# A change to a kernel

A Trainium2 kernel in raw Bass. Each change is traced through the code before it is run; then its result is given, and at the end why.

## The inputs

From the reference program:

~~~python
D_MODEL = 1024
BATCH = 1
SEQ = 2048
DEPTH = 1
DEC_BATCH = 8
DEC_SEQ = 4
PAST_LEN = 512
PAGE_SIZE = 128
H_A = 4
DH_A = 64
DV_A = 2 * DH_A
W_A = H_A * DV_A
H_B = 8
DH_B = 64
W_B = H_B * DH_B
Q_BLOCK = 128
EPS = 1e-6
NEG_INF = -1e30
FORGET_BIAS = 3.0
_SIZES = (2 * H_A * DH_A, 2 * H_A * DH_A, W_A, W_A, W_B, W_B, W_B, H_B, W_B, D_MODEL, D_MODEL)
D_IN = sum(_SIZES)
kernel_name = 'diff_fox_gated_hybrid_step'
_drawn_inputs = setup_inputs
def setup_inputs(seed: int = 0) -> dict:
    key = jax.random.key(seed)
    ks = jax.random.split(key, 32)
    n_pages = PAST_LEN // PAGE_SIZE
    n_used = DEC_BATCH * n_pages
    n_pool = n_used + (n_used + 3) // 4
    def nrm(k, shape, s=1.0):
        return s * jax.random.normal(k, shape, jnp.float32)
    return {
        'x_prompt': nrm(ks[0], (BATCH, SEQ, D_MODEL)),
        'x_sample': nrm(ks[1], (DEC_BATCH, DEC_SEQ, D_MODEL)),
        'cache_a_k': nrm(ks[2], (DEPTH, n_pool, PAGE_SIZE, 2, H_A, DH_A)),
        'cache_a_v': nrm(ks[3], (DEPTH, n_pool, PAGE_SIZE, H_A, DV_A)),
        'cache_b_k': nrm(ks[4], (DEPTH, n_pool, PAGE_SIZE, H_B, DH_B)),
        'cache_b_v': nrm(ks[5], (DEPTH, n_pool, PAGE_SIZE, H_B, DH_B)),
        'cache_b_logf': jax.nn.log_sigmoid(FORGET_BIAS + nrm(ks[6], (DEPTH, n_pool, PAGE_SIZE, H_B))),
        'page_table': jax.random.permutation(ks[7], n_pool)[:n_used].reshape(DEC_BATCH, n_pages).astype(jnp.int32),
        'c_prompt': nrm(ks[8], (BATCH, D_MODEL)),
        'c_sample': nrm(ks[9], (DEC_BATCH, D_MODEL)),
        'w_ada': nrm(ks[10], (DEPTH, D_MODEL, 3 * D_MODEL), D_MODEL ** -0.5),
        'b_ada': nrm(ks[11], (DEPTH, 3 * D_MODEL), 0.1),
        'w_in': nrm(ks[12], (DEPTH, D_MODEL, D_IN), D_MODEL ** -0.5),
        'b_f': FORGET_BIAS + nrm(ks[13], (DEPTH, H_B), 0.5),
        'g_q_a': 1.0 + nrm(ks[14], (DEPTH, DH_A), 0.02),
        'g_k_a': 1.0 + nrm(ks[15], (DEPTH, DH_A), 0.02),
        'g_q_b': 1.0 + nrm(ks[16], (DEPTH, DH_B), 0.02),
        'g_k_b': 1.0 + nrm(ks[17], (DEPTH, DH_B), 0.02),
        'lambda_q1': nrm(ks[18], (DEPTH, DH_A), 0.1),
        'lambda_k1': nrm(ks[19], (DEPTH, DH_A), 0.1),
        'lambda_q2': nrm(ks[20], (DEPTH, DH_A), 0.1),
        'lambda_k2': nrm(ks[21], (DEPTH, DH_A), 0.1),
        'g_sub_a': 1.0 + nrm(ks[22], (DEPTH, DV_A), 0.02),
        'w_out_a': nrm(ks[23], (DEPTH, W_A, D_MODEL), W_A ** -0.5),
        'w_out_b': nrm(ks[24], (DEPTH, W_B, D_MODEL), W_B ** -0.5),
        'w_o': nrm(ks[25], (DEPTH, D_MODEL, D_MODEL), D_MODEL ** -0.5),
    }
def setup_inputs(seed=0):
    import zlib
    import numpy as np
    out = dict(_drawn_inputs(seed))
    spreads = {}
    factors = {'cache_b_logf': 4.401,
     'g_q_a': 8.0,
     'g_k_a': 3.031,
     'g_q_b': 8.0,
     'g_k_b': 2.83,
     'lambda_q2': 5.886,
     'lambda_k2': 4.073,
     'g_sub_a': 8.0}
    for name, (base, spread) in spreads.items():
        noise = np.random.default_rng([zlib.crc32(name.encode()), seed]).standard_normal(out[name].shape)
        drawn = base * np.exp(spread * noise) if base else spread * noise
        out[name] = __import__('jax').numpy.asarray(drawn.astype(out[name].dtype))
    for name, factor in factors.items():
        out[name] = (out[name] * factor).astype(out[name].dtype)
    return out
~~~

## The kernel

This version passes the check below. Parts that the changes do not touch are left out, as marked.

~~~python
from contextlib import ExitStack
import numpy as np
import concourse.bass as bass
from concourse import mybir
P = 128
F32 = mybir.dt.float32
F32R = mybir.dt.float32r
BF16 = mybir.dt.bfloat16
I32 = mybir.dt.int32
ALU = mybir.AluOpType
ACT = mybir.ActivationFunctionType
AX = mybir.AxisListType
# ... lines 13 to 18 left out
HA, HB, DH, DVA = 4, 8, 64, 128
# ... lines 20 to 23 left out
HALF = TILES // 2
GROUP = 4
# ... lines 26 to 34 left out
class Tally:
    def __init__(self, sem, base=0):
        self.sem, self.base, self.n = sem, base, 0
    def inc(self, ins):
        self.n += 1
        ins.then_inc(self.sem, 1)
    def wait(self, eng):
        eng.wait_ge(self.sem, self.base + self.n)
# ... lines 43 to 67 left out
    def sb(name, shape, dt=F32):
        return ctx.enter_context(nc.sbuf_tensor(f"{tag}_{name}", shape, dt))
# ... lines 70 to 84 left out
    sb, _, _ = tools(k, k.ctx, "keep")
# ... lines 86 to 103 left out
    k.neg_lam = sb("neg_lam", [P, 1])
# ... lines 105 to 111 left out
def constants(k):
    nc, t = k.nc, k.t
    with ExitStack() as ctx:
        sb, ps, sem = tools(k, ctx, "const")
# ... lines 116 to 120 left out
        steps = sem("steps")
        with nc.Block() as block:
            @block.sync
            def _(sp):
                for n, name in enumerate(("lambda_q1", "lambda_k1", "lambda_q2", "lambda_k2")):
                    sp.dma_start(lam_in[:, n, :], t[name].to_broadcast([P, DH])).then_inc(loaded, 16)
# ... lines 127 to 143 left out
            def _(dve):
# ... lines 145 to 148 left out
                step.wait(dve)
# ... lines 150 to 152 left out
                step.wait(dve)
# ... lines 154 to 158 left out
def modulation(k):
    nc, t = k.nc, k.t
    RING = 3
    NC = 3 * D // 512
    R = SR + 1
    with ExitStack() as ctx:
        sb, ps, sem = tools(k, ctx, "ada")
# ... lines 166 to 171 left out
        acc = ps("acc", [R, NC, 512])
# ... lines 173 to 177 left out
        with nc.Block() as block:
            @block.sync
            def _(sp):
# ... lines 181 to 183 left out
                for kt in range(KD):
# ... lines 185 to 187 left out
                    if kt == 1:
                        sp.dma_start(bias[:], t["b_ada"].to_broadcast([R, 3 * D])).then_inc(b_loaded, 16)
# ... lines 190 to 197 left out
            def _(dve):
                dve.wait_ge(sig_done, 1)
                nc.vector.tensor_tensor(c_silu[:], c_silu[:], c_in[:], ALU.mult).then_inc(silu_done, 1)
# ... lines 201 to 204 left out
                nc.vector.tensor_tensor(ada[:], acc[:].rearrange("p a b -> p (a b)"), bias[:], ALU.add).then_inc(ada_done, 1)
                dve.wait_ge(ada_done, 1)
                nc.vector.tensor_scalar(ada[:, D:2 * D], ada[:, D:2 * D], 1.0, None, ALU.add).then_inc(ada_done, 1)
# ... lines 208 to 229 left out
def normalise(k, half):
    nc, t = k.nc, k.t
    NG = HALF // GROUP
# ... lines 233 to 235 left out
    with ExitStack() as ctx:
        sb, ps, sem = tools(k, ctx, f"norm{half}")
# ... lines 238 to 247 left out
        with nc.Block() as block:
            @block.sync
            def _(sp):
                for g, pn, tn in groups:
                    if g >= 2:
                        sp.wait_ge(xn_done, g - 1)
                    src = x_v[half * NG + g] if tn == GROUP else xs_v
                    dst = x_in[0:pn, g % 2, :, :] if tn == GROUP else x_in[0:pn, g % 2, 0, :]
                    sp.dma_start(dst, src).then_inc(loaded[g % 2], 16)
# ... lines 257 to 262 left out
            def _(act):
                n = 0
                for g, pn, tn in groups:
# ... lines 266 to 274 left out
                    if tn == GROUP:
                        for kt in range(KD):
# ... lines 277 to 280 left out
                            src = ps_t[:, n % 4, :]
                            sc, sh = k.scaleT[:, kt, SR:SR + 1], k.shiftT[:, kt, SR:SR + 1]
                            nc.scalar.activation(hf[:, n % 2, :], src, ACT.Identity, scale=sc, bias=sh).then_inc(hf_done, 1)
                            nc.scalar.activation(hi, src, ACT.Identity, scale=sc, bias=sh).then_inc(hf_done, 1)
                            n += 1
            @block.vector
            def _(dve):
                n, m, seen = 0, 0, 0
                for g, pn, tn in groups:
                    seen += tn
                    dve.wait_ge(ss_done, seen)
                    nc.vector.tensor_scalar(rstd[0:pn, g % 2, 0:tn], ss[0:pn, g % 2, 0:tn], 1.0 / D, EPS, ALU.mult, ALU.add).then_inc(rstd_done, 1)
# ... lines 293 to 299 left out
                    for kt in range(KD):
# ... lines 301 to 304 left out
                        else:
                            dve.wait_ge(turned, n + 1)
                            nc.vector.tensor_tensor(hf[:, n % 2, 0:SR], ps_t[:, n % 4, 0:SR], k.scaleT[:, kt, 0:SR], ALU.mult).then_inc(hf_done, 1)
                            m += 1
                            dve.wait_ge(hf_done, m)
                            nc.vector.tensor_tensor(hf[:, n % 2, 0:SR], hf[:, n % 2, 0:SR], k.shiftT[:, kt, 0:SR], ALU.add).then_inc(hf_done, 1)
# ... lines 311 to 338 left out
def project(k, half):
    nc, t = k.nc, k.t
    T = HALF + half
    R = 4 if T % 2 == 0 else 3
# ... lines 343 to 366 left out
    for n, (_, _, kind, _) in enumerate(tiles):
# ... lines 368 to 371 left out
    with ExitStack() as ctx:
        sb, ps, sem = tools(k, ctx, f"proj{half}")
# ... lines 374 to 398 left out
        with nc.Block() as block:
# ... lines 400 to 406 left out
            def turned_high(act, n):
# ... lines 408 to 411 left out
                nc.scalar.activation(turned_parts[HI][:, i % 2, :, :], ps_t[:, turn_index[n] % 2, :, :],
                                     ACT.Copy).then_inc(t_hi_done, 1)
# ... lines 414 to 432 left out
            def _(sp):
                for s in range(R):
                    sp.sem_inc(stored[s], 16)
                sp.dma_start(wf_raw[:], w_in[:, C_F:C_F + HB].rearrange("(a p) n -> p a n", p=P)).then_inc(wf_loaded, 16)
                for n, name in enumerate(g_names):
                    sp.dma_start(gains[:, n, :], t[name].to_broadcast([P, DH])).then_inc(g_loaded, 16)
# ... lines 439 to 455 left out
                for n, (c, j, kind, b) in enumerate(tiles):
                    pn = rows_of(j)
                    src = out[0:pn, n % R, :]
                    if kind == "v":
                        sp.wait_ge(z_read, M0 + n + 1 + R)
                        sp.dma_start(out_rows("v_ab"[0:2] + "ab"[b], j), src).then_inc(stored[n % R], 16)
                    else:
                        sp.wait_ge(norm_done, dve_before[n])
                        if kind == "gate":
                            sp.dma_start(dram_rows(k.gates, j)[:, b * W:(b + 1) * W], src).then_inc(stored[n % R], 16)
                        elif kind == "k":
                            sp.dma_start(out_rows("k_" + "ab"[b], j), src).then_inc(stored[n % R], 16)
# ... lines 468 to 479 left out
            def _(act):
                act.sem_inc(z_read, R)
# ... lines 482 to 487 left out
                for n, (c, j, kind, b) in enumerate(tiles):
                    pn = rows_of(j)
                    src = z[0:pn, n % R, :]
                    act.wait_ge(z_done, M0 + n + 1)
                    if kind == "v":
# ... lines 493 to 497 left out
                        nc.scalar.activation(out[0:pn, n % R, :], src, ACT.Copy).then_inc(z_read, 1)
                    else:
                        if n >= 2 and dve_before[n - 2]:
                            act.wait_ge(norm_done, dve_before[n - 2])
                        nc.scalar.activation(z_sb[0:pn, n % 2, :], src, ACT.Copy)
                        func = ACT.Sigmoid if kind == "gate" else ACT.Square
                        nc.scalar.activation(sq[0:pn, n % 2, :], src, func).then_inc(z_read, 1)
# ... lines 505 to 509 left out
            def _(dve):
# ... lines 511 to 515 left out
                def split(c, par, kt):
                    dve.wait_ge(w_loaded[kt], 16 * (c + 1))
                    step.inc(nc.vector.tensor_copy(w_parts[HI][:, par, kt, :], w_raw[:, kt, :]))
                    step.wait(dve)
# ... lines 520 to 539 left out
                for n in (0, 2):
                    nc.vector.tensor_scalar(gains[:, n, :], gains[:, n, :], DH ** -0.5, None, ALU.mult)
                for n, (c, j, kind, b) in enumerate(tiles):
# ... lines 543 to 550 left out
                    if kind == "gate":
                        nc.vector.tensor_tensor(dst, zi, si, ALU.mult).then_inc(norm_done, 1)
                    elif kind != "v":
                        step.inc(nc.vector.reduce_sum(ss[0:pn, :], si.rearrange("p (u d) -> p u d", d=DH), AX.X))
                        step.wait(dve)
                        nc.vector.tensor_scalar(rstd[0:pn, :], ss[0:pn, :], 1.0 / DH, EPS, ALU.mult, ALU.add).then_inc(mean_done, 1)
# ... lines 557 to 562 left out
                    if kind in "qk":
                        z3 = zi.rearrange("p (u d) -> p u d", d=DH)
                        dve.wait_ge(rstd_done, turn_index[n] + 1)
                        step.inc(nc.vector.tensor_tensor(z3, z3, rstd[0:pn, :].unsqueeze(2).to_broadcast([pn, 8, DH]), ALU.mult))
                        step.wait(dve)
                        gain = gains[0:pn, 2 * b + (kind == "k"), :].unsqueeze(1).to_broadcast([pn, 8, DH])
                        nc.vector.tensor_tensor(dst.rearrange("p (u d) -> p u d", d=DH), z3, gain, ALU.mult).then_inc(norm_done, 1)
# ... lines 570 to 608 left out
def forget(k):
    nc, t = k.nc, k.t
    ALL = TILES + 1
    with ExitStack() as ctx:
        sb, ps, sem = tools(k, ctx, "forget")
# ... lines 614 to 621 left out
        before = sb("before", [P, HB, TILES])
# ... lines 623 to 628 left out
        loaded, made, filled, act_step, dve_step = (sem(n) for n in ("loaded", "made", "filled", "act_step", "dve_step"))
# ... lines 630 to 632 left out
        with nc.Block() as block:
            @block.gpsimd
            def _(pool):
# ... lines 636 to 641 left out
                nc.gpsimd.iota(group_pos[:], pattern=[[512, TILES // GROUP], [0, GROUP]], base=0,
                               channel_multiplier=0).then_inc(made, 1)
            @block.sync
            def _(sp):
                sp.dma_start(bf[:], t["b_f"].to_broadcast([P, HB])).then_inc(loaded, 16)
# ... lines 647 to 656 left out
            def _(act):
                step = Tally(act_step)
                act.wait_ge(x_done, 1)
                step.inc(nc.scalar.activation(ab[:], x[:], ACT.Abs))
                step.wait(act)
                step.inc(nc.scalar.activation(ab[:], ab[:], ACT.Exp, scale=-1.0))
                step.wait(act)
                step.inc(nc.scalar.activation(ab[:], ab[:], ACT.Ln, bias=1.0))
                act.wait_ge(turned, 1)
                nc.scalar.activation(rows_hi[:], ps_t[:, :, 0:P], ACT.Copy).then_inc(hi_done, 1)
            @block.vector
            def _(dve):
                step = Tally(dve_step)
                dve.wait_ge(loaded, 16)
                nc.vector.tensor_tensor(x[:], k.logf[:], bf[:].unsqueeze(1).to_broadcast([P, ALL, HB]), ALU.add).then_inc(x_done, 1)
                dve.wait_ge(act_step, 3)
                step.inc(nc.vector.tensor_scalar(x[:], x[:], 0.0, None, ALU.min))
                step.wait(dve)
                nc.vector.tensor_tensor(k.logf[:], x[:], ab[:], ALU.subtract).then_inc(logf_done, 1)
                dve.wait_ge(made, 1)
                for u in range(2 * HA):
                    slope = SLOPES[u % HA]
                    step.inc(nc.vector.tensor_scalar(bias[:, u, :], pos[:], slope, None, ALU.mult))
                    nc.vector.tensor_scalar(k.max_shift[:, u, :], group_pos[:], slope, None, ALU.mult)
                step.inc(nc.vector.memset(k.max_shift[:, 2 * HA:NU, :], 0.0))
                step.wait(dve)
                for u in range(2 * HA):
                    nc.vector.tensor_scalar(bias_c[:, u, :], bias[:, u, :], -SLOPES[u % HA] * (SEQ - 512), None, ALU.add)
# ... lines 685 to 687 left out
                for h in range(HB):
                    last = nc.vector.tensor_tensor_scan(incl[:, h, :], ones[:, 0:TILES], total[:, h, :], 0.0, ALU.mult, ALU.add)
                step.inc(last)
                step.wait(dve)
                step.inc(nc.vector.tensor_tensor(before[:], total, incl[:], ALU.subtract))
                step.wait(dve)
# ... lines 694 to 699 left out
            def _(pe):
                pe.wait_ge(made, 1)
# ... lines 702 to 710 left out
def maxima(k):
# ... lines 712 to 716 left out
    N = 2 * TILES
    with ExitStack() as ctx:
        sb, ps, sem = tools(k, ctx, "max")
# ... lines 720 to 730 left out
        with nc.Block() as block:
            @block.sync
            def _(sp):
                def load(u, s):
                    sp.dma_start(q[s][0:DH, :].bitcast(F32).unsqueeze(1), q_u[ds(u, 1)].rearrange("u d s -> d u s")).then_inc(loaded[s], 16)
                    sp.dma_start(kb[s][0:DH, :].bitcast(F32).unsqueeze(1), k_u[ds(u, 1)].rearrange("u d s -> d u s")).then_inc(loaded[s], 16)
                    sp.dma_start(kb[s][DH:A, :].bitcast(F32).unsqueeze(1), bias_u[ds(u, 1)].rearrange("u c s -> c u s")).then_inc(loaded[s], 16)
                for s in range(2):
                    load(s, s)
                with sp.Fori(1, NU // 2) as i:
                    for s in range(2):
                        sp.wait_ge(s_done, i * N + ((s + 1) * TILES - N))
# ... lines 743 to 748 left out
            def _(pool):
                nc.gpsimd.memset(ones[DH:A, :], 1.0).then_inc(ones_done, 1)
                cache_f = t["cache_b_logf"].rearrange("z n r h -> (z n) r h")
                pool.dma_start(k.pages[:], t["page_table"].rearrange("b n -> (b n)").unsqueeze(0)).then_inc(pages_in, 16)
# ... lines 753 to 759 left out
            def _(act):
                act.wait_ge(ones_done, 1)
                for s in range(2):
                    nc.scalar.activation(q[s][DH:A, :], ones[DH:A, :], ACT.Copy).then_inc(ones_done, 1)
                act.wait_ge(turned, 1)
                nc.scalar.activation(rows[HI][:], s_ps[:, 0, 0:2 * P].rearrange("p (g c) -> p g c", g=2), ACT.Copy).then_inc(hi_done, 1)
            @block.vector
            def _(dve):
                dve.sem_inc(max_done, 1)
                with dve.Fori(0, NU // 2) as i:
                    for n in range(N):
                        s, qt = n // TILES, n % TILES
                        dve.wait_ge(s_done, i * N + (n + 1))
# ... lines 773 to 779 left out
            def _(pe):
                pe.wait_ge(ones_done, 3)
                with pe.Fori(0, NU // 2) as i:
                    for n in range(N):
# ... lines 784 to 786 left out
                        pe.wait_ge(max_done, i * N + max(n, 1))
# ... lines 788 to 800 left out
def attention_a(k):
    nc, t = k.nc, k.t
    dv = DVA
    VW = 2 + 2 * dv
    LW = 2 + dv
    v_in = t["v_a_prompt"].rearrange("(t p) c -> p t c", p=P)
    o_out = k.o_a[0:SEQ].rearrange("(t p) c -> p t c", p=P)
    TURNS = HA
    unit = lambda ap: ap.rearrange("a (b d) s -> (a b) d s", b=2)
    q_hi, q_lo, k_hi, k_lo = (unit(x) for x in (k.q_hi, k.q_lo, k.k_hi, k.k_lo))
    nm_u = k.neg_max.rearrange("c (u t) p -> u c (t p)", t=TILES)
    NGR = TILES // GROUP
# ... lines 813 to 819 stand in the diff
        sb, ps, sem = tools(k, ctx, "att_a")
        q2 = [sb(f"q2_{s}", [P, SEQ], F32R) for s in range(2)]
        qm = [sb(f"qm_{s}", [AUG, SEQ], F32R) for s in range(2)]
        k2 = [sb(f"k2_{s}", [P, SEQ], F32R) for s in range(2)]
        km = [sb(f"km_{s}", [AUG, SEQ], F32R) for s in range(2)]
        ones = sb("ones", [P, SEQ // 2])
        zero = sb("zero", [P, TILES])
        bias = [sb(f"bias{s}", [P, TILES]) for s in range(2)]
        v_raw = [sb(f"v_raw{s}", [P, TILES, dv]) for s in range(2)]
        v = [sb(f"v{s}", [P, TILES, VW], F32R) for s in range(2)]
        pf = sb("pf", [P, PR, 512])
# ... lines 831 to 837 stand in the diff
        acc = ps("acc", [P, GROUP, 512])
        loaded = [sem("loaded0"), sem("loaded1")]
        ones_done, s_done, p_done, split_done, pv_done, v_done, dve_step, pool_step = (
            sem(n) for n in ("ones_done", "s_done", "p_done", "split_done", "pv_done", "v_done", "dve_step", "pool_step"))
        low_done, acc_read, o_done = sem("low_done"), sem("acc_read"), sem("o_done")
# ... lines 843 to 848 stand in the diff
                def load(i, s):
                    u = i + s * HA
                    row = lambda ap: ap[ds(u, 1)].rearrange("u d s -> d u s")
                    to = lambda tile, a, b: tile[a:b, :].bitcast(F32).unsqueeze(1)
                    for dst, src in ((to(q2[s], 0, DH), row(q_hi)), (to(q2[s], DH, P), row(q_lo)),
                                     (to(qm[s], 0, DH), row(q_hi)), (to(qm[s], DH, AUG), row(nm_u)),
                                     (to(k2[s], 0, DH), row(k_hi)), (to(k2[s], DH, P), row(k_hi)),
                                     (to(km[s], 0, DH), row(k_lo)),
                                     (bias[s][:].unsqueeze(1), row(k.bias_col)),
                                     (v_raw[s][:], v_in[:, :, ds(i * dv, dv)])):
                        sp.dma_start(dst, src).then_inc(loaded[s], 16)
                def store(i):
                    for g in range(NGR):
                        sp.wait_ge(o_done, i * NGR + (g + 1))
                        sp.dma_start(o_out[:, g * GROUP:(g + 1) * GROUP, ds(i * dv, dv)], o[:, g % 2, :, :]).then_inc(stored[g % 2], 16)
                for s in range(2):
                    sp.sem_inc(stored[s], 16)
                    load(0, s)
                with sp.Fori(1, TURNS) as i:
                    for s in range(2):
                        if s == 1:
                            store(i - 1)
                        sp.wait_ge(pv_done, i * N + ((s + 1) * NS - N))
                        load(i, s)
                store(TURNS - 1)
                for s in range(2):
                    sp.wait_ge(stored[s], 16 * TURNS * NGR // 2 + 16)
            @block.gpsimd
            def _(pool):
# ... lines 878 to 880 left out
                def split_v(i, s):
                    pool.wait_ge(loaded[s], i * LOADS + LOADS)
                    nc.gpsimd.tensor_tensor(v[s][:, :, 2:2 + dv], v_raw[s][:], zero[:].unsqueeze(2).to_broadcast([P, TILES, dv]),
                                            ALU.add).then_inc(pool_step, 1)
                    pool.wait_ge(pool_step, i * 2 + (s + 1))
                    nc.gpsimd.tensor_tensor(v[s][:, :, 2 + dv:VW], v_raw[s][:], v[s][:, :, 2:2 + dv].bitcast(F32),
# ... lines 887 to 890 left out
                    for s in range(2):
                        split_v(i, s)
            @block.scalar
            def _(act):
                act.wait_ge(ones_done, 1)
                for s in range(2):
                    for c in range(2):
                        nc.scalar.activation(km[s][DH:AUG, c * (SEQ // 2):(c + 1) * (SEQ // 2)], ones[DH:AUG, :], ACT.Copy)
# ... lines 899 to 909 stand in the diff
                        act.wait_ge(s_done, i * N + (n + 1))
                        if n >= PR:
                            act.wait_ge(split_done, i * N + (n - PR + 1))
                        w = 512 - P * max(0, kt - 4 * g)
# ... lines 914 to 946 stand in the diff
                        step.wait(dve)
                        nc.vector.tensor_tensor(o[:, g % 2, :, :], raw[:, G % 2, :, :], o0[:, g * GROUP:(g + 1) * GROUP, :],
                                                ALU.add).then_inc(o_done, 1)
                    for n, (s, g, kt) in enumerate(steps):
                        w = 512 - P * max(0, kt - 4 * g)
                        dve.wait_ge(p_done, i * N + (n + 1))
                        if n >= PR:
                            dve.wait_ge(pv_done, i * N + (n - PR + 1))
                        step.inc(nc.vector.tensor_copy(parts[HI][:, n % PR, 0:w], pf[:, n % PR, 0:w]))
# ... lines 956 to 963 stand in the diff
            def _(pe):
                pe.wait_ge(ones_done, 3)
                with pe.Fori(0, TURNS) as i:
                    def scores(n):
                        s, g, kt = steps[n]
                        off = P * max(0, kt - 4 * g)
                        w = 512 - off
                        qs, ks = slice(g * 512 + off, (g + 1) * 512), slice(kt * P, (kt + 1) * P)
                        if n % NS == 0:
                            pe.wait_ge(loaded[s], i * LOADS + LOADS)
                        if n >= 4:
                            pe.wait_ge(p_done, i * N + (n - 3))
# ... lines 976 to 980 left out
                        last.then_inc(s_done, 1)
                    for n in range(AHEAD):
                        scores(n)
                    for n, (s, g, kt) in enumerate(steps):
                        if n + AHEAD < N:
                            scores(n + AHEAD)
                        if n % NS == 0:
# ... lines 988 to 998 stand in the diff
                        last.then_inc(pv_done, 1)
def attention_b(k):
    nc, t = k.nc, k.t
    dv = DH
    VW = P + dv
    v_in = t["v_b_prompt"].rearrange("(t p) c -> p t c", p=P)
    o_out = k.o_b[0:SEQ].rearrange("(t p) c -> p t c", p=P)
    TURNS = HB // 2
    unit = lambda ap: ap.rearrange("a (b d) s -> (a b) d s", b=2)
    q_hi, q_lo, k_hi, k_lo = (unit(x) for x in (k.q_hi, k.q_lo, k.k_hi, k.k_lo))
    nm_u = k.neg_max.rearrange("c (u t) p -> u c (t p)", t=TILES)
    NGR = TILES // GROUP
    steps = [(s, g, kt) for s in range(2) for g in range(NGR) for kt in range(4 * g + 4)]
    N, NS = len(steps), len(steps) // 2
# ... lines 1013 to 1019 stand in the diff
        qm = [sb(f"qm_{s}", [AUG, SEQ], F32R) for s in range(2)]
        k2 = [sb(f"k2_{s}", [P, SEQ], F32R) for s in range(2)]
        km = [sb(f"km_{s}", [AUG, SEQ], F32R) for s in range(2)]
        ones = sb("ones", [P, SEQ // 2])
        zero = sb("zero", [P, TILES])
        bias = [sb(f"bias{s}", [P, TILES]) for s in range(2)]
        v_raw = [sb(f"v_raw{s}", [P, TILES, dv]) for s in range(2)]
        v = [sb(f"v{s}", [P, TILES, VW], F32R) for s in range(2)]
# ... lines 1028 to 1030 left out
        recip = sb("recip", [P, 2, GROUP])
        o = sb("o", [P, 2, GROUP, dv])
        s_ps = ps("s_ps", [P, 4, 512])
        acc = ps("acc", [P, 2, 512])
        turned = ps("turned", [P, 2, GROUP, P])
        loaded = [sem("loaded0"), sem("loaded1")]
        ones_done, s_done, p_done, split_done, pv_done, v_done, dve_step, pool_step = (
            sem(n) for n in ("ones_done", "s_done", "p_done", "split_done", "pv_done", "v_done", "dve_step", "pool_step"))
        acc_read, turned_done, o_done = sem("acc_read"), sem("turned_done"), sem("o_done")
        stored = [sem("stored0"), sem("stored1")]
        LOADS = 9 * 16
        NG = 2 * NGR
        ends = [n for n in range(N) if n + 1 == N or steps[n + 1][1] != steps[n][1]]
        group_of = lambda n: steps[n][0] * NGR + steps[n][1]
        with nc.Block() as block:
            @block.sync
            def _(sp):
                def load(i, s):
                    u = i * 2 + (2 * HA + s)
                    row = lambda ap: ap[ds(u, 1)].rearrange("u d s -> d u s")
                    to = lambda tile, a, b: tile[a:b, :].bitcast(F32).unsqueeze(1)
                    for dst, src in ((to(q2[s], 0, DH), row(q_hi)), (to(q2[s], DH, P), row(q_lo)),
# ... lines 1053 to 1055 left out
                                     (bias[s][:].unsqueeze(1), row(k.bias_col)),
                                     (v_raw[s][:], v_in[:, :, ds(i * 2 * DH + s * DH, dv)])):
                        sp.dma_start(dst, src).then_inc(loaded[s], 16)
                def store(i, s):
                    for g in range(NGR):
                        G = s * NGR + g
                        sp.wait_ge(o_done, i * NG + (G + 1))
                        sp.dma_start(o_out[:, g * GROUP:(g + 1) * GROUP, ds(i * 2 * DH + s * DH, dv)],
                                     o[:, G % 2, :, :]).then_inc(stored[G % 2], 16)
                for s in range(2):
                    sp.sem_inc(stored[s], 16)
                    load(0, s)
                with sp.Fori(1, TURNS) as i:
                    for s in range(2):
                        store(i - 1, s)
                        sp.wait_ge(pv_done, i * N + ((s + 1) * NS - N))
# ... lines 1072 to 1074 left out
                for s in range(2):
                    sp.wait_ge(stored[s], 16 * TURNS * NG // 2 + 16)
            @block.gpsimd
            def _(pool):
# ... lines 1079 to 1081 left out
                def split_v(i, s):
                    pool.wait_ge(loaded[s], i * LOADS + LOADS)
                    nc.gpsimd.tensor_tensor(v[s][:, :, 0:dv], v_raw[s][:], zero[:].unsqueeze(2).to_broadcast([P, TILES, dv]),
                                            ALU.add).then_inc(pool_step, 1)
                    pool.wait_ge(pool_step, i * 2 + (s + 1))
                    nc.gpsimd.tensor_tensor(v[s][:, :, P:VW], v_raw[s][:], v[s][:, :, 0:dv].bitcast(F32),
# ... lines 1088 to 1094 left out
            def _(act):
                act.wait_ge(ones_done, 1)
                for s in range(2):
                    for c in range(2):
                        nc.scalar.activation(km[s][DH:AUG, c * (SEQ // 2):(c + 1) * (SEQ // 2)], ones[DH:AUG, :], ACT.Copy)
                    nc.scalar.activation(v[s][:, :, dv:P], ones[:, 0:TILES * DH].rearrange("p (t c) -> p t c", c=DH), ACT.Copy).then_inc(ones_done, 1)
                with act.Fori(0, TURNS) as i:
                    def take(m):
                        G = group_of(m)
                        act.wait_ge(pv_done, i * N + (m + 1))
                        act.wait_ge(turned_done, i * NG + (G + 1))
                        nc.scalar.activation(o_t[:, G % 2, :], acc[:, G % 2, :], ACT.Copy).then_inc(acc_read, 1)
                    for n, (s, g, kt) in enumerate(steps):
                        if n % NS == 0:
                            act.wait_ge(loaded[s], i * LOADS + LOADS)
                        act.wait_ge(s_done, i * N + (n + 1))
                        if n >= PR:
                            act.wait_ge(split_done, i * N + (n - PR + 1))
# ... lines 1113 to 1115 left out
                        if n - LATE in ends:
                            take(n - LATE)
                    take(N - 1)
            @block.vector
            def _(dve):
                with dve.Fori(0, TURNS) as i:
                    step = Tally(dve_step, i * (N + NG))
                    def finish(m):
                        G = group_of(m)
                        dve.wait_ge(turned_done, i * NG + (G + 3))
                        step.inc(nc.vector.reciprocal(recip[:, G % 2, :], turned[:, G % 2, :, dv]))
                        step.wait(dve)
                        dve.wait_ge(stored[G % 2], i * (8 * NG) + 16 * (G // 2 + 1))
                        nc.vector.tensor_tensor(o[:, G % 2, :, :], turned[:, G % 2, :, 0:dv],
                                                recip[:, G % 2, :].unsqueeze(2).to_broadcast([P, GROUP, dv]), ALU.mult).then_inc(o_done, 1)
                    for n, (s, g, kt) in enumerate(steps):
                        w = 512 - P * max(0, kt - 4 * g)
                        dve.wait_ge(p_done, i * N + (n + 1))
                        if n >= PR:
                            dve.wait_ge(pv_done, i * N + (n - PR + 1))
                        step.inc(nc.vector.tensor_copy(parts[HI][:, n % PR, 0:w], pf[:, n % PR, 0:w]))
# ... lines 1137 to 1144 stand in the diff
            def _(pe):
                pe.wait_ge(ones_done, 3)
                pe.sem_inc(turned_done, 2)
                with pe.Fori(0, TURNS) as i:
                    def scores(n):
                        s, g, kt = steps[n]
                        off = P * max(0, kt - 4 * g)
                        w = 512 - off
# ... lines 1153 to 1155 left out
                        if n >= 4:
                            pe.wait_ge(p_done, i * N + (n - 3))
# ... lines 1158 to 1163 left out
                    def turn(m):
                        G = group_of(m)
                        pe.wait_ge(acc_read, i * NG + (G + 1))
                        if G >= 2:
                            pe.wait_ge(o_done, i * NG + (G - 1))
                        for j in range(GROUP):
                            last = nc.tensor.transpose(turned[:, G % 2, j, :], o_t[:, G % 2, j * P:(j + 1) * P], k.ident[:])
# ... lines 1171 to 1173 left out
                    for n, (s, g, kt) in enumerate(steps):
                        if n + AHEAD < N:
                            scores(n + AHEAD)
                        if n - LATE - 1 in ends:
                            turn(n - LATE - 1)
                        if n % NS == 0:
                            pe.wait_ge(v_done, i * 2 + (s + 1))
                        pe.wait_ge(split_done, i * N + (n + 1))
                        G = group_of(n)
                        if kt == 0 and G >= 2:
                            pe.wait_ge(acc_read, i * NG + (G - 1))
                        off = P * max(0, kt - 4 * g)
                        w = 512 - off
                        out = acc[:, G % 2, off:512]
# ... lines 1188 to 1190 left out
                        last = nc.tensor.matmul(acc[0:dv, G % 2, off:512], v[s][:, kt, P:VW], p_hi, start=False, stop=False,
                                                skip_group_check=True)
                        last.then_inc(pv_done, 1)
                    turn(N - 1)
def sample(k):
    nc, t = k.nc, k.t
    ROWS = 4 * HB
# ... lines 1198 to 1202 left out
    with ExitStack() as ctx:
        sb, ps, sem = tools(k, ctx, "smp")
# ... lines 1205 to 1229 left out
        neg_max, sums, recip = sb("neg_max", [ROWS, 2]), sb("sums", [ROWS, 2]), sb("recip", [ROWS, 2])
# ... lines 1231 to 1242 left out
        names = ("pool_step", "filled", "made", "small", "consts", "dve_step", "lf_turned", "f_scanned", "f_ready",
                 "fn_ready", "fn_copied", "prepared", "turned", "kt_act", "kt_dve", "s_done", "past_b", "max_done",
                 "p_done", "pt_ready", "pt_copied", "pv_done", "own_done", "dve_recip", "picked", "added")
        S = {n: sem(n) for n in names}
        with nc.Block() as block:
            @block.sync
            def _(sp):
                def page(b, g):
                    return sp.value_load(k.pages[0:1, ds(b * NPG + g, 1)], min_val=0, max_val=NPOOL - 1)
                def load(b, s, what):
                    at = [page(b, g) for g in range(NPG)]
                    for n in (2 * what, 2 * what + 1):
                        for g in range(NPG):
                            sp.dma_start(kv[s][n][:, g:g + 1, :], caches[n][ds(at[g], 1)].rearrange("n r c -> r n c")).then_inc(kv_in[s][n], 16)
                def next_k(b, s):
                    sp.wait_ge(S["turned"], b * 8 - 8)
                    load(b, s, 0)
                def next_v(b, s):
                    sp.wait_ge(S["pv_done"], b - 1)
                    load(b, s, 1)
                for what in range(2):
                    load(0, 0, what)
                    load(1, 1, what)
                next_k(2, 0)
                with sp.Fori(1, TURNS - 1) as i:
                    next_k(i * 2 + 1, 1)
                    next_v(i * 2, 0)
                    next_k(i * 2 + 2, 0)
# ... lines 1271 to 1279 left out
            def _(pool):
# ... lines 1281 to 1293 left out
                def select_(ap, pattern, cm, base, fill, op=ALU.is_ge):
                    step.inc(g.affine_select(out=ap, in_=ap, compare_op=op, fill=fill, base=base, pattern=pattern, channel_multiplier=cm))
                    step.wait(pool)
# ... lines 1297 to 1305 left out
                g.memset(fence[:], 0.0).then_inc(S["made"], 1)
# ... lines 1307 to 1320 left out
            def _(dve):
                v = nc.vector
                step = Tally(S["dve_step"])
                def go(ins):
                    step.inc(ins)
                    step.wait(dve)
                dve.wait_ge(S["made"], 1)
# ... lines 1328 to 1330 left out
                go(v.tensor_scalar(weight[:], map_i[:], 0.25, None, ALU.mult))
                go(v.tensor_scalar(sums[:, 0:1], k.neg_lam[0:ROWS, :], -1.0, None, ALU.add))
                go(v.tensor_tensor(weight[:], weight[:], sums[:, 0:1], ALU.mult))
                go(v.tensor_scalar(weight[:], weight[:], 1.0, None, ALU.add))
                go(v.tensor_scalar(past_bias[:], col_i[:], slope[:], None, ALU.mult))
                tf = t_i[:].rearrange("p b t -> p (b t)")
                go(v.tensor_scalar(causal[:], tf, row_qf[:], NEG, ALU.is_gt, ALU.mult))
                go(v.tensor_scalar(causal_a[:], tf, slope[:], None, ALU.mult))
                go(v.tensor_tensor(causal_a[:], causal_a[:], causal[:], ALU.add))
                go(v.tensor_scalar(match[:, 1, :], tf, row_qf[:], None, ALU.is_equal))
                go(v.tensor_scalar(match[:, 0, :], match[:, 1, :], weight[:], None, ALU.mult))
                over = lambda ap: ap.unsqueeze(1).to_broadcast([ROWS, NB, SR])
# ... lines 1343 to 1352 left out
                step.inc(last)
# ... lines 1354 to 1359 left out
                go(v.tensor_tensor_scan(f_past[:], ones[:], ps_f, 0.0, ALU.mult, ALU.add))
# ... lines 1361 to 1365 left out
                def prepare(b, s):
                    v.tensor_copy(q_blk[s][:].unsqueeze(1), q_all[:, ds(b, 1)])
                    v.tensor_copy(sel_b[s][:].unsqueeze(2), select[:, :, ds(b, 1), :])
                    v.tensor_copy(pick_b[s][:].unsqueeze(1), pick_f[:, ds(b, 1), :]).then_inc(S["prepared"], 1)
                dve.sem_inc(S["added"], 1)
                prepare(0, 0)
                prepare(1, 1)
                def biased(b):
                    dve.wait_ge(S["s_done"], b + 1)
                    v.tensor_tensor(sc[:, 0, 0:PAST], ps_s[:, 0, :], past_bias[:], ALU.add)
                    v.tensor_tensor(sc[:, :, PAST:KEYS].unsqueeze(2), ps_n[:, 0:2 * SR].rearrange("p (c k) -> p c k", c=2).unsqueeze(2),
                                    new_bias[:, :, ds(b, 1), :], ALU.add).then_inc(S["max_done"], 1)
# ... lines 1378 to 1380 left out
                def own_columns(b):
                    dve.wait_ge(S["pv_done"], b + 1)
                    dve.wait_ge(S["dve_recip"], b + 1)
                    for c in range(2):
                        last = v.scalar_tensor_tensor(o_own[:, c, :], ps_o[:, c, :], recip[:, c:c + 1], own[:, c, :], ALU.mult, ALU.mult)
                    last.then_inc(S["own_done"], 1)
                def add(b):
                    dve.wait_ge(S["picked"], b + 1)
                    v.tensor_tensor(o_sum[:], ps_o[0:SR, :, :], o_sum[:], ALU.add).then_inc(S["added"], 1)
                    dve.wait_ge(S["added"], b + 2)
                biased(0)
                def body(i, s, first, last):
# ... lines 1393 to 1397 left out
                    if not first:
                        add(b - 1)
# ... lines 1400 to 1402 left out
                    v.reciprocal(recip[:], sums[:]).then_inc(S["dve_recip"], 1)
# ... lines 1404 to 1410 left out
                add(NB - 1)
            @block.scalar
            def _(act):
                a = nc.scalar
                def k_turned(b):
                    for n in range(1, 8, 2):
                        act.wait_ge(S["turned"], b * 8 + (n + 1))
                        a.activation(kT[:, n // 4, n % 4, :], ps_t[:, 1, :], ACT.Copy).then_inc(S["kt_act"], 1)
                def probabilities(b, first=False):
                    act.wait_ge(S["s_done"], b + 1)
                    a.activation(sc[:, 1, 0:PAST], ps_s[:, 1, :], ACT.Copy).then_inc(S["past_b"], 1)
# ... lines 1422 to 1437 left out
            def _(pe):
# ... lines 1439 to 1467 left out
                pe.wait_ge(S["made"], 1)
# ... lines 1469 to 1472 left out
                def pick(b, s):
                    pe.wait_ge(S["made"], 1)
# ... lines 1475 to 1478 left out
                def body(i, s, first, last):
# ... lines 1480 to 1485 left out
                    pe.wait_ge(S["made"], 1)
# ... lines 1487 to 1505 left out
                    done.then_inc(S["pv_done"], 1)
                iterate(pe, body)
                pick(NB - 1, 1)
def merge(k):
# ... lines 1510 to 1515 left out
    with ExitStack() as ctx:
        sb, ps, sem = tools(k, ctx, "mrg")
# ... lines 1518 to 1537 left out
        S = {n: sem(n) for n in names}
# ... lines 1539 to 1543 left out
        with nc.Block() as block:
            @block.sync
            def _(sp):
                def load_o(tile, pn):
                    for n, src in enumerate((k.o_a, k.o_b)):
                        sp.dma_start(ob[0:pn, n * W:(n + 1) * W], where(tile, pn, src)).then_inc(S["o_in"], 16)
# ... lines 1550 to 1552 left out
                def load_x(tile, pn):
                    src = x_in[P][ds(tile * P, P)] if pn == P else x_in[SR]
                    sp.dma_start(x[0:pn, :], src).then_inc(S["x_in"], 16)
# ... lines 1556 to 1559 left out
                sp.sem_inc(S["stored"], 16)
                sp.dma_start(gain[:], t["g_sub_a"].to_broadcast([P, DVA])).then_inc(S["gain_in"], 16)
# ... lines 1562 to 1573 left out
                sp.dma_start(res[:], k.ada_gate[SR:SR + 1, :].to_broadcast([P, D])).then_inc(S["res_in"], 16)
# ... lines 1575 to 1604 left out
            def _(act):
# ... lines 1606 to 1627 left out
                def w_high(kts):
                    for kt in kts:
                        act.wait_ge(w_in[kt % NW], 16 * (kt // NW + 1))
                        a.activation(w[HI][:, kt, :], w_slots[kt % NW], ACT.Copy).then_inc(S["w_hi_done"], 1)
# ... lines 1632 to 1645 left out
            def _(dve):
                v = nc.vector
                halves = lambda ap: ap.rearrange("p a b -> p (a b)")
                def gated(n, pn):
# ... lines 1650 to 1653 left out
                    step.wait(dve)
                    v.tensor_scalar(ms[0:pn, :], ms[0:pn, :], 1.0 / DVA, EPS, ALU.mult, ALU.add).then_inc(S["mean_done"], 1)
# ... lines 1656 to 1659 left out
                    step.wait(dve)
# ... lines 1661 to 1665 left out
                def low(n, pn, hi_done, parts, done):
# ... lines 1667 to 1671 left out
                def combine(n, pn, first):
# ... lines 1673 to 1677 left out
                    v.tensor_tensor(y2[0:pn, :], halves(ps_y[0:pn, 2:4, :]), mix[0:pn, D:2 * D], ALU.mult).then_inc(S["y_step"], 1)
                    dve.wait_ge(S["y_step"], n + 1)
                    v.tensor_tensor(y[0:pn, :], y[0:pn, :], y2[0:pn, :], ALU.add).then_inc(S["y_done"], 1)
                def finish(n, pn):
                    dve.wait_ge(S["o_ready"], n + 2)
                    dve.wait_ge(S["res_in"], 16 if pn == P else 32)
                    dve.wait_ge(S["x_in"], n * 16 + 16)
                    dve.wait_ge(S["stored"], n * 16 + 16)
                    v.tensor_tensor(out[0:pn, :], halves(ps_o[0:pn, :, :]), res[0:pn, :], ALU.mult).then_inc(S["scaled"], 1)
                    dve.wait_ge(S["scaled"], n + 2)
                    v.tensor_tensor(out[0:pn, :], out[0:pn, :], x[0:pn, :], ALU.add).then_inc(S["out_done"], 1)
# ... lines 1689 to 1697 left out
                dve.sem_inc(S["scaled"], 1)
                dve.wait_ge(S["gain_in"], 16)
                v.tensor_scalar(gain[:], gain[:], 1.0 - LAM_INIT, None, ALU.mult).then_inc(S["gain_done"], 1)
# ... lines 1701 to 1720 left out
            def _(pe):
# ... lines 1722 to 1761 left out
                pe.sem_inc(S["o_ready"], 1)
# ... lines 1763 to 1799 left out
~~~

## The check

Each version is built for the chip and then run in the instruction-level simulator with its race detector on. The run must end, and the outputs must be finite and agree with the reference within bounds. A version can fail by a data race, a semaphore race, a deadlock, NaN or inf, wrong values, a read of memory that it has not written, or a refusal by the build. The simulator fills memory that was never written with NaN and refuses most reads of bytes that still belong to an earlier tile. The race detector takes semaphore waits and drains, with what follows from them, as order. Queue order serves between TensorE's matmuls and transposes, except in the row-tile case below; on another engine it does not order a compute instruction's write after an earlier compute instruction's read, whatever the distance. It also counts as data races, when nothing orders them, two engines on one PSUM bank and 32-partition quadrant, reads included; two matmuls from different row tiles of one tiling mode into one bank and quadrant; and two Pool instructions in which different Q7 cores both read or both write the same 16 partitions, the cores being counted from each operand's start partition. A wait on an engine's compute instruction covers its earlier compute instructions. Most reads of SBUF or PSUM bytes last written under another tensor's name are refused, padding included.

## Change 1, to the kernel above

~~~diff
--- before.py
+++ after.py
@@ -813,7 +813,6 @@
     steps = [(s, g, kt) for s in range(2) for g in range(NGR) for kt in range(4 * g + 4)]
     N, NS = len(steps), len(steps) // 2
     AHEAD = 3
-    LATE = 1
     PR = 4
     AUG = DH + 2
     with ExitStack() as ctx:
@@ -831,7 +830,7 @@
         parts = [sb("p_hi", [P, PR, 512], F32R), sb("p_lo", [P, PR, 512], F32R)]
         low = sb("low", [P, GROUP, dv])
         raw = sb("raw", [P, 2, GROUP, dv])
-        recip = sb("recip", [P, GROUP])
+        recip = sb("recip", [P, 2, GROUP])
         o0 = sb("o0", [P, TILES, dv])
         o = sb("o", [P, 2, GROUP, dv])
         s_ps = ps("s_ps", [P, 4, 512])
@@ -843,6 +842,11 @@
         stored = [sem("stored0"), sem("stored1")]
         LOADS = 9 * 16
         NG = 2 * NGR
+        ends = [n for n in range(N) if n + 1 == N or steps[n + 1][1] != steps[n][1]]
+        NQ = NG * GROUP
+        def tile_of(m):
+            s, g, kt = steps[m]
+            return (s * NGR + g, kt - 4 * g) if kt >= 4 * g else None
         with nc.Block() as block:
             @block.sync
             def _(sp):
@@ -899,11 +903,10 @@
                     nc.scalar.activation(v[s][:, :, 0:2], ones[:, 0:2 * TILES].rearrange("p (t c) -> p t c", c=2), ACT.Copy).then_inc(ones_done, 1)
                 with act.Fori(0, TURNS) as i:
                     def low_part(m):
-                        s, g, kt = steps[m]
-                        G = s * NGR + g
-                        act.wait_ge(pv_done, i * N + (m + 1))
-                        nc.scalar.activation(low[:], acc[:, :, 2 + dv:VW], ACT.Copy).then_inc(low_done, 1)
-                    ends = [n for n in range(N) if n + 1 == N or steps[n + 1][1] != steps[n][1]]
+                        if tile_of(m):
+                            _, j = tile_of(m)
+                            act.wait_ge(pv_done, i * N + (m + 1))
+                            nc.scalar.activation(low[:, j, :], acc[:, j, 2 + dv:VW], ACT.Copy).then_inc(low_done, 1)
                     for n, (s, g, kt) in enumerate(steps):
                         if n % NS == 0:
                             act.wait_ge(loaded[s], i * LOADS + LOADS)
@@ -914,33 +917,33 @@
                         col = 12 + kt - 4 * g
                         nc.scalar.activation(pf[:, n % PR, 0:w], s_ps[:, n % 4, 0:w], ACT.Exp,
                                              bias=bias[s][:, col:col + 1]).then_inc(p_done, 1)
-                        if n - LATE in ends:
-                            low_part(n - LATE)
+                        if n >= 1:
+                            low_part(n - 1)
                     low_part(N - 1)
             @block.vector
             def _(dve):
-                dve.sem_inc(acc_read, 1)
+                dve.sem_inc(acc_read, GROUP)
                 with dve.Fori(0, TURNS) as i:
-                    ends = [n for n in range(N) if n + 1 == N or steps[n + 1][1] != steps[n][1]]
-                    PER = N + NGR * 2 + NGR * 3
+                    PER = N + NQ + NGR + NGR * 2
                     step = Tally(dve_step, i * PER)
+                    def take(m):
+                        if tile_of(m):
+                            G, j = tile_of(m)
+                            dve.wait_ge(pv_done, i * N + (m + 1))
+                            step.inc(nc.vector.reciprocal(recip[:, G % 2, j:j + 1], acc[:, j, 0:1]))
+                            dve.wait_ge(low_done, i * NQ + (G * GROUP + j + 1))
+                            nc.vector.tensor_tensor(raw[:, G % 2, j, :], acc[:, j, 2:2 + dv], low[:, j, :], ALU.add).then_inc(acc_read, 1)
                     def finish(m):
                         s, g, kt = steps[m]
                         G = s * NGR + g
-                        src = acc[:, :, 2:2 + dv]
-                        dve.wait_ge(pv_done, i * N + (m + 1))
-                        dve.wait_ge(low_done, i * (2 * NGR) + (G + 1))
-                        step.inc(nc.vector.reciprocal(recip[:], acc[:, :, 0]))
-                        nc.vector.tensor_tensor(raw[:, G % 2, :, :], src, low[:], ALU.add).then_inc(acc_read, 1)
                         step.wait(dve)
                         if s == 1:
-                            step.inc(nc.vector.tensor_scalar(recip[:], recip[:], k.neg_lam[:], None, ALU.mult))
+                            step.inc(nc.vector.tensor_scalar(recip[:, G % 2, :], recip[:, G % 2, :], k.neg_lam[:], None, ALU.mult))
                             step.wait(dve)
-                        dve.wait_ge(acc_read, i * (2 * NGR) + (G + 2))
-                        scale = recip[:].unsqueeze(2).to_broadcast([P, GROUP, dv])
+                        dve.wait_ge(acc_read, i * NQ + ((G + 2) * GROUP))
+                        scale = recip[:, G % 2, :].unsqueeze(2).to_broadcast([P, GROUP, dv])
                         if s == 0:
                             step.inc(nc.vector.tensor_tensor(o0[:, g * GROUP:(g + 1) * GROUP, :], raw[:, G % 2, :, :], scale, ALU.mult))
-                            step.wait(dve)
                             return
                         dve.wait_ge(stored[g % 2], i * (8 * NGR) + 16 * (g // 2 + 1))
                         step.inc(nc.vector.tensor_tensor(raw[:, G % 2, :, :], raw[:, G % 2, :, :], scale, ALU.mult))
@@ -956,8 +959,11 @@
                         step.wait(dve)
                         nc.vector.tensor_tensor(parts[LO][:, n % PR, 0:w], pf[:, n % PR, 0:w],
                                                 parts[HI][:, n % PR, 0:w].bitcast(F32), ALU.subtract).then_inc(split_done, 1)
-                        if n - LATE in ends:
-                            finish(n - LATE)
+                        if n >= 1:
+                            take(n - 1)
+                        if n - 3 in ends:
+                            finish(n - 3)
+                    take(N - 1)
                     finish(N - 1)
                     assert step.n == PER
             @block.tensor
@@ -988,11 +994,11 @@
                             pe.wait_ge(v_done, i * 2 + (s + 1))
                         pe.wait_ge(split_done, i * N + (n + 1))
                         G = s * NGR + g
-                        if kt == 0:
-                            pe.wait_ge(acc_read, i * (2 * NGR) + (G + 1))
                         off = max(0, kt - 4 * g)
                         for j in range(off, GROUP):
                             stop = kt == 4 * g + j
+                            if kt == 0:
+                                pe.wait_ge(acc_read, i * NQ + (G * GROUP + j + 1))
                             lhs = slice((j - off) * P, (j - off + 1) * P)
                             nc.tensor.matmul(acc[:, j, 0:VW], parts[HI][:, n % PR, lhs], v[s][:, kt, :], start=kt == 0, stop=False)
                             last = nc.tensor.matmul(acc[:, j, 0:LW], parts[LO][:, n % PR, lhs], v[s][:, kt, 0:LW], start=False, stop=stop)
@@ -1013,7 +1019,7 @@
     AHEAD = 3
     PR = 4
     AUG = DH + 2
-    LATE = 1
+    LATE = 2
     with ExitStack() as ctx:
         sb, ps, sem = tools(k, ctx, "att_b")
         q2 = [sb(f"q2_{s}", [P, SEQ], F32R) for s in range(2)]
@@ -1137,8 +1143,8 @@
                         step.wait(dve)
                         nc.vector.tensor_tensor(parts[LO][:, n % PR, 0:w], pf[:, n % PR, 0:w],
                                                 parts[HI][:, n % PR, 0:w].bitcast(F32), ALU.subtract).then_inc(split_done, 1)
-                        if n - 2 * LATE in ends:
-                            finish(n - 2 * LATE)
+                        if n - LATE - 2 in ends:
+                            finish(n - LATE - 2)
                     finish(N - 1)
                     assert step.n == N + NG
             @block.tensor
~~~

### Trace

1. Hunks in order.
- attention_a drops `LATE = 1`.
- `recip` grows to `[P, 2, GROUP]`, 16 bytes more per partition.
- `ends`, `NQ = NG * GROUP` and `tile_of` are added.
- ACT `low_part` copies one column `j` of `acc` into `low[:, j, :]`, one step late, and increments `low_done` per tile.
- DVE seeds `acc_read` with GROUP, changes `PER`, adds `take(m)`, moves `finish` three steps late, and removes a `step.wait(dve)` after the `o0` write.
- PE waits on `acc_read` per `j` at `kt == 0`.
- attention_b sets `LATE = 2`, and DVE `finish` runs at `n - LATE - 2`.

2. Numbers. TILES is 2048/128 = 16, so NGR = 4, NG = 8, NQ = 32, NS = 4+8+12+16 = 40, N = 80. `ends` = 3, 11, 23, 39, 43, 51, 63, 79. `tile_of` is set for the last four steps of each group: m = 0..3 (G=0), 8..11 (G=1), 20..23, 36..39, 40..43, up to 76..79 (G=7). `acc[:, j, :]` is 512 fp32, 2 KiB, so each `j` is one PSUM bank over all 128 partitions.

3. Count of `PER`. Per trip there are 80 copies, 32 reciprocals, 4 `o0` writes, and 4×2 increments for s == 1 (`neg_lam`, the `raw` scale). The sum 124 equals 80+32+4+8. `finish(n - 3)` fires for ends 3..63 at n = 6..66, and `finish(N - 1)` covers 79. The assert holds.

4. Does anything keep ACT and DVE apart on bank `j`? The old DVE code ran `dve.wait_ge(low_done, i * (2 * NGR) + (G + 1))` before `reciprocal(recip[:], acc[:, :, 0])`, so the ACT read of `acc` had completed first. The new `take` has this order:
- `dve.wait_ge(pv_done, i * N + (m + 1))`
- `reciprocal(recip[:, G % 2, j:j + 1], acc[:, j, 0:1])`
- `dve.wait_ge(low_done, ...)`

The `low_done` wait now follows the reciprocal.

5. First trip, i = 0, m = 0, tile (0, 0).
- ACT issues the exp for n = 1, waits `pv_done >= 1`, and reads `acc[:, 0, 130:258]`.
- DVE, at n = 1, waits `p_done >= 2`, copies, subtracts, waits `pv_done >= 1`, and reads `acc[:, 0, 0:1]`.

Is ACT's read ordered before DVE's? DVE knows `p_done >= 2`, which is the exp of n = 1. That exp precedes `low_part(0)` in ACT's queue and so does not cover it. `pv_done >= 1` comes from PE step 0, whose own waits (`v_done >= 1`, `split_done >= 1`, `acc_read >= 1` to `acc_read >= 4`, which the seed meets; `p_done` for `scores(3)` not applied as 3 < 4) do not reach `low_part(0)` either.

Is DVE's read ordered before ACT's? ACT has waited on `s_done >= 2` and `pv_done >= 1`, and its `split_done` wait starts only at n = 4. None of these follows the reciprocal.

Both reads are released by the same `pv_done` increment, on the same bank and all four quadrants. The Trainium skill, PSUM — Partial Sum Buffer, states that a ScalarE read and a VectorE read on one bank and quadrant collide even at disjoint columns. The check counts this pair as a data race. It is unordered on every schedule.

6. The pair repeats. At m = 21 (G=2, j=1), DVE at n = 22 has `p_done >= 23`, the exp just before `low_part(21)`. At m = 79, DVE's last `p_done >= i*80 + 80` precedes `low_part(79)`. All 32 tiles per trip carry the conflict.

7. PE against readers of bank `j`. Step kt writes only `j >= off`, so after `stop` at `kt == 4 * g + j` bank `j` rests until the next group. At `kt == 0` PE waits `acc_read >= G*4 + j + 1`. With the seed of 4, G=0 needs 1..4 and passes at once. G=1, j=0 needs 5, the first add, which reads bank 0 after `low_done >= 1`. A wait on that add covers the earlier reciprocal. At i = 1, G=0, j=3 the need is 36, the add of tile 79. This side is closed.

8. Deadlock in attention_a? PE step 4 at j=3 needs `acc_read >= 8`, which is `take(3)`, issued at DVE n = 4. That needs `p_done >= 5`, `pv_done >= 4` and `low_done >= 4`. ACT exp 4 needs `split_done >= 1`, and `low_part(3)` follows it with `pv_done >= 4`. All depend on PE steps up to 3 and `scores(4)`, issued earlier. No cycle forms.

9. Reuse of `low[:, j, :]`. ACT's write for G+1 waits on `pv_done` of a step after PE's `acc_read` wait for that `j`, which follows the DVE read of `low[:, j, :]`. For G=4, `low_part(40)` waits `pv_done >= 41`, and step 40 waited `acc_read >= 17`, the add of m = 36. Order follows through PE.

10. `finish` against `take`.
- `finish(3)` at n = 6 waits `acc_read >= 8`, met by `take(3)` at n = 4.
- `finish(39)` (G=3, slot 1) runs at n = 42, after `take(40)` and `take(41)` write slot 0. It needs (3+2)×4 = 20 and the count stands at 22.
- `finish(79)` needs 36, after `take(79)`.
- `take(0)` of the next trip writes slot 0, last read by `finish(63)`, with `step.wait(dve)` lines between.

All four `j` of a `recip` slot are written before `finish` reads them, behind the opening `step.wait(dve)`.

11. The removed `step.wait(dve)` after the `o0` write. The next `step.wait(dve)`, after the copy of n+1, waits on the full count and covers it. The next write to that `raw` slot is many steps later, and `o0` is read at s == 1. Nothing is exposed.

12. attention_b with `LATE = 2`. ACT `take(m)` runs after exp m+2, PE `turn(m)` at n = m+3, DVE `finish(m)` at n = m+4.
- `turn(3)` at n = 6 needs `acc_read >= 1` from `take(3)` after exp 5, which needs `pv_done >= 4` and `turned_done >= 1` (seed 2). Both are met.
- `finish(39)` at DVE n = 43 needs `turn(39)` at PE n = 42, which needs `take(39)` and `o_done >= 2` from `finish(11)`.
- PE step 44 (G=5) needs `acc_read >= 4`, given by `take(39)`.
- `turn(43)` at n = 46 needs `o_done >= 3`, from `finish(23)`.
- Ends up to 63 fire inside the loop, and 79 after it.

The increments inside `turn` stand in lines left out. The printed waits show no cycle.

13. Weighing. The build should accept the kernel: the assert holds, operands are fp32 reads of PSUM by ACT and DVE with one PSUM input each, and growth is small. The traced waits all resolve. The one fault found is the reciprocal on `acc[:, j, 0:1]` ahead of the `low_done` wait, unordered against ACT's copy from the same bank. It is present on every schedule and first met at i = 0, m = 0 of attention_a. The forecast is a data race of the PSUM bank kind.

Verdict before the run: it fails with a data race (chance of passing: 4 in 100).

### Result

The version failed with a data race.

~~~text
PsumBankConflict: PSUM bank conflict (core 0): Activation READ(att_a_acc) and the earlier DVE READ(att_a_acc) both use PSUM bank 4, partitions 0-31, and nothing orders them: the earlier instruction is DVE instruction #1168 and engine Activation is only synchronized with DVE instructions through #1165.
Prior Instruction I-11665 : DVE Reciprocal wait:S[att_a_pv_done]>=R[DVE_tmp_11646] out=[dt.float32@att_a_recip_set:[[8, 128], [1, 1]]] in=[dt.float32@att_a_acc_set:[[2048, 128], [1, 1]]]  update:S[att_a_dve_step]++1
Current Instruction I-11182 : ACT Activation wait:S[att_a_pv_done]>=R[Activation_tmp_11173] out=[dt.float32@att_a_low_set:[[512, 128], [1, 128]]] in=[dt.float32@att_a_acc_set+130:[[2048, 128], [1, 128]], 0, 1, 0] func=ActivationFunctionType.Copy  update:S[att_a_low_done]++1
~~~

## Trying a fix

Steps 4 and 5 found this fault. Earlier I-11665, DVE instruction #1168, is the `recip` reciprocal of `att_a_acc`; current I-11182 is the `low` copy at offset 130. Activation is synchronized only through #1165. The reciprocal must follow `low_done`; no printed place repeats this slip.

~~~diff
--- before.py
+++ after.py
@@ -931,6 +931,6 @@
                             G, j = tile_of(m)
                             dve.wait_ge(pv_done, i * N + (m + 1))
+                            dve.wait_ge(low_done, i * NQ + (G * GROUP + j + 1))
                             step.inc(nc.vector.reciprocal(recip[:, G % 2, j:j + 1], acc[:, j, 0:1]))
-                            dve.wait_ge(low_done, i * NQ + (G * GROUP + j + 1))
                             nc.vector.tensor_tensor(raw[:, G % 2, j, :], acc[:, j, 2:2 + dv], low[:, j, :], ALU.add).then_inc(acc_read, 1)
                     def finish(m):
~~~

Both DVE reads of bank `j` now follow ACT's copy, and ACT's next copy of that bank follows them through `acc_read` and `pv_done`. Counts and space are unchanged. No cycle forms: `low_part(m)` needs only ACT's exp `m + 1`, for which DVE has already waited, and `pv_done`. What remains is a fault hidden behind this one, most likely in attention_b with `LATE = 2`, though its printed waits trace cleanly. Chance of passing: 90 in 100.

The patched version passed the check.

The run confirms that the swapped wait clears the reported conflict and that no second fault stood behind it in the simulator; the patched version was not run on a chip. The patch cures the fault. It gives up only the chance for the small reciprocal to overlap ACT's copy of the same bank, which was the conflict itself. The per-tile `take`, the later `finish` and `LATE = 2` stay, though no run tested the attention_b hunks alone.

## Why change 1 failed

The deciding rule stands in the check and in the Trainium skill, PSUM — Partial Sum Buffer: two engines on one bank and quadrant must be ordered, reads and disjoint columns included. A shared `pv_done` wait orders each reader only after PE. The original kernel was protected by its `low_done` wait ahead of the reciprocal.

A chip would be harmed whenever the two reads overlap: that page reports `PSUM_COLLISION`, status 1004, and wrong data for colliding readers (not run for this kernel).

The trace in hindsight. Steps 4 and 5 decided it, and they hold: they found the `low_done` wait behind the reciprocal and no order in either direction between the two reads of `acc[:, j]`. Recounts agree: N = 80, NQ = 32, `PER` = 124, `acc_read` needs of 5, 8, 17, 20 and 36.

Step 2 derived TILES = 16 from SEQ and P, its definition being left out. Step 12 rested on left-out increments in `turn`, and said so. The result settles step 13's expectation that the build accepts. The patched version keeps the `attention_b` edits and the removed `step.wait(dve)`, so the conclusions of steps 11 and 12 hold in the simulator. No second fault showed.

To carry over. When a PSUM evacuation shared by ScalarE and VectorE is split or reordered, check that every access to a bank and 32-partition quadrant by one engine is ordered, by a wait in one direction or the other or by what follows from waits, against the other engine's accesses to the same bank and quadrant, reads against reads included. A common wait on the producing matmul orders neither reader against the other, even at disjoint columns.
